# A change to a kernel

A Trainium2 kernel in Tile. Each change is traced through the code before it is run; then its result is given, and at the end why.

## The inputs

From the reference program:

~~~python
D_MODEL = 1024
BATCH = 1
SEQ = 1024
DEPTH = 2
GRID_W = 64
CTX_LEN = 256
N_EVEN = (DEPTH + 1) // 2
N_ODD = DEPTH // 2
D_FF = -(-8 * D_MODEL // (3 * 256)) * 256
RMS_EPS = 1e-6
FOURIER_CH = D_MODEL // 2
FOURIER_GROUPS = 4
FOURIER_GDIM = FOURIER_CH // FOURIER_GROUPS
HY_CH = D_MODEL - FOURIER_CH
HY_ORDER = 2
HY_SHORT = 3
HY_BANDS = 16
HY_EMB = 1 + 2 * HY_BANDS
HY_FILTER_HID = 64
HY_FAST_DECAY = 0.3
HY_SLOW_DECAY = 1.5
HY_DECAY_TARGET = 1e-2
AB_IN = FOURIER_CH + (HY_ORDER + 1) * HY_CH
NA_HEADS = 16
NA_HEAD_DIM = D_MODEL // NA_HEADS
NA_KH_MAX = 8
NA_KW = 16
NA_QCOLS = NA_KW
NA_KCOLS = 2 * NA_KW
kernel_name = "hybrid_fnet_hyena_natten_dit"
_drawn_inputs = setup_inputs
def setup_inputs(seed: int = 0) -> dict:
    key = jax.random.key(seed)
    ks = jax.random.split(key, 26)
    D = D_MODEL
    def nrm(k, shape, s):
        return jax.random.normal(k, shape, jnp.float32) * s
    return {
        "x": nrm(ks[0], (BATCH, SEQ, D), 1.0),
        "c": nrm(ks[1], (BATCH, D), 1.0),
        "ctx": nrm(ks[2], (BATCH, CTX_LEN, D), 1.0),
        "c_ctx": nrm(ks[3], (D,), 1.0),
        "ada_w": nrm(ks[4], (DEPTH, D, 6 * D), 0.5 * D ** -0.5),
        "ada_b": nrm(ks[5], (DEPTH, 6 * D), 0.02),
        "norm1_g": 1.0 + nrm(ks[6], (DEPTH, D), 0.02),
        "norm2_g": 1.0 + nrm(ks[7], (DEPTH, D), 0.02),
        "ffn_w_gate": nrm(ks[8], (DEPTH, D, D_FF), D ** -0.5),
        "ffn_w_up": nrm(ks[9], (DEPTH, D, D_FF), D ** -0.5),
        "ffn_w_down": nrm(ks[10], (DEPTH, D_FF, D), D_FF ** -0.5),
        "ab_w_in": nrm(ks[11], (N_EVEN, D, AB_IN), D ** -0.5),
        "ab_w_out": nrm(ks[12], (N_EVEN, FOURIER_CH + HY_CH, D), D ** -0.5),
        "hy_conv_w": nrm(ks[13], (N_EVEN, HY_SHORT, (HY_ORDER + 1) * HY_CH), HY_SHORT ** -0.5),
        "hy_conv_b": nrm(ks[14], (N_EVEN, (HY_ORDER + 1) * HY_CH), 0.02),
        "hy_f_w1": nrm(ks[15], (N_EVEN, HY_EMB, HY_FILTER_HID), HY_EMB ** -0.5),
        "hy_f_b1": nrm(ks[16], (N_EVEN, HY_FILTER_HID), 0.02),
        "hy_f_freq": 1.0 + nrm(ks[17], (N_EVEN, HY_FILTER_HID), 0.02),
        "hy_f_w2": nrm(ks[18], (N_EVEN, HY_FILTER_HID, HY_FILTER_HID), HY_FILTER_HID ** -0.5),
        "hy_f_b2": nrm(ks[19], (N_EVEN, HY_FILTER_HID), 0.02),
        "hy_f_w3": nrm(ks[20], (N_EVEN, HY_FILTER_HID, 2 * HY_ORDER * HY_CH), HY_FILTER_HID ** -0.5),
        "hy_bias": nrm(ks[21], (N_EVEN, HY_ORDER, HY_CH), 0.5),
        "na_w_qkv": nrm(ks[22], (N_ODD, D, 3 * D), D ** -0.5),
        "na_w_out": nrm(ks[23], (N_ODD, D, D), D ** -0.5),
        "na_rpb": nrm(ks[24], (N_ODD, NA_HEADS, 2 * NA_KH_MAX - 1, 2 * NA_KW - 1), 0.1),
        "final_g": 1.0 + nrm(ks[25], (D,), 0.02),
    }
def setup_inputs(seed=0):
    import zlib
    import numpy as np
    out = dict(_drawn_inputs(seed))
    spreads = {}
    factors = {'norm1_g': 8.0,
     'norm2_g': 6.653,
     'hy_conv_b': 8.0,
     'hy_f_w1': 3.333,
     'hy_f_b1': 8.0,
     'hy_f_freq': 8.0,
     'hy_f_w2': 2.947,
     'hy_f_b2': 8.0,
     'hy_f_w3': 3.165,
     'na_rpb': 8.0,
     'final_g': 2.813}
    for name, (base, spread) in spreads.items():
        noise = np.random.default_rng([zlib.crc32(name.encode()), seed]).standard_normal(out[name].shape)
        drawn = base * np.exp(spread * noise) if base else spread * noise
        out[name] = __import__('jax').numpy.asarray(drawn.astype(out[name].dtype))
    for name, factor in factors.items():
        out[name] = (out[name] * factor).astype(out[name].dtype)
    return out
~~~

## The kernel

This version passes the check below. Parts that the changes do not touch are left out, as marked.

~~~python
import math
from contextlib import ExitStack, nullcontext
import numpy as np
import concourse.bass as bass
import concourse.tile as tile
from concourse import mybir
from concourse.masks import make_identity
F32 = mybir.dt.float32
F32R = mybir.dt.float32r
F16 = mybir.dt.float16
AF = mybir.ActivationFunctionType
ALU = mybir.AluOpType
AX = mybir.AxisListType.X
MUL, ADD, SUB, MAX, MIN = ALU.mult, ALU.add, ALU.subtract, ALU.max, ALU.min
P = 128
D = 1024
KB = D // P
# ... lines 18 to 20 left out
HC = 512
# ... lines 22 to 42 left out
    st = (np.arange(n, dtype=f) * f(1.0 / (n - 1))).astype(f)
# ... lines 44 to 49 left out
def hyena_consts(L):
    f = np.float32
    H = L // 2
    nb = H // P
# ... lines 54 to 131 left out
    for e in (0, 1):
        for j, part in enumerate(_parts16(vf[2 * e][:Q])):
            vfe[:, :, e, j] = part.reshape(nq, P, nb, P).transpose(2, 1, 0, 3)
        for j, part in enumerate(_parts16(vi[2 * e][:, :Q])):
            vie[e, :, :, j] = part.reshape(nb, P, Q)
        i, swap = (1, True) if e == 0 else (3, False)
        for j, part in enumerate(_parts16(halves(vf[i], swap))):
            vfo[:, :, e, j] = part.reshape(nb, P, nb, P).transpose(2, 1, 0, 3)
        for j, part in enumerate(_parts16(halves(vi[i].T, swap).T)):
            vio[:, e, :, :, j] = part.reshape(nb, P, 2, Q).transpose(2, 0, 1, 3)
    vie = vie.reshape(2, 2, nq, P, 2, Q).transpose(1, 3, 0, 2, 4, 5)
    vio = vio[:, ::-1].transpose(0, 3, 1, 2, 4, 5)
    out.update(vfe=vfe.reshape(nb, P, 2 * H), vfo=vfo.reshape(nb, P, 4 * H),
               vke=vie.reshape(2, P, 4 * H), vko=vio.reshape(2, P, 8 * H))
    for k, v in (("vje", vie), ("vjo", vio)):
        out[k] = v.reshape(v.shape[:-1] + (2, P)).transpose(5, 0, 1, 2, 3, 4, 6).reshape(2, 2, P, -1)
# ... lines 148 to 150 left out
    nb = H // P
# ... lines 152 to 156 left out
def make_consts():
# ... lines 158 to 170 left out
    for i, m in enumerate((c, s)):
        for j, part in enumerate(_hilo(m)):
            fc[i, :, j] = part.reshape(4, P, 512)
# ... lines 174 to 183 left out
    for t, L in (("l", LAT), ("c", CTX)):
        g = np.concatenate([np.cos(cc), np.sin(cc)], axis=1) / math.sqrt(L * P)
        h, lo = _hilo(g)
        out["cg_" + t] = np.stack([h, lo])
# ... lines 188 to 193 left out
    out["sgn"] = sg
# ... lines 195 to 198 left out
    out["mask"] = mk
# ... lines 200 to 216 left out
class Builder:
    def __init__(self, ctx, tc, a, out, taps=None, stop=None):
# ... lines 219 to 236 left out
        self.sq = {}
# ... lines 238 to 242 left out
    def follow(self, ins):
        return self.tc.issue_after(ins) if ins is not None else nullcontext()
# ... lines 245 to 247 left out
    def S4(self, dt=F32, w=1024):
        return self.p4.tile([P, w], dt, tag="s4", name=self.nm("s4"))
    def S2(self, dt=F32, w=512):
        return self.p2.tile([P, w], dt, tag="s2", name=self.nm("s2"))
    def G(self, dt=F32, w=512):
        return self.pg.tile([P, w], dt, tag="g", name=self.nm("g"))
# ... lines 254 to 260 left out
    def PS(self):
        self.pk = (self.pk + 1) % self.banks
        return self.PQ() if self.pk >= 6 else self.pp.tile([P, 512], F32, tag="ps", name=self.nm("ps"))
    def PP(self):
        return self.pp.tile([P, 512], F32, tag="ps", name=self.nm("ps"))
    def PQ(self):
        return self.pq.tile([P, 512], F32, tag="pq", name=self.nm("pq"))
    def W(self, tag, name, dt=F32, w=1024):
        return self.pw.tile([P, w], dt, tag=tag, name=self.nm(name), bufs=4 if tag == "ws" else 2)
# ... lines 270 to 273 left out
    def ld(self, out, in_):
        self.last_ld = self.nc.sync.dma_start(out, in_).ins
    def lda(self, out, in_):
        self.nc.scalar.dma_start(out, in_)
    def ldr(self, out, in_):
        self.last_ldr = self.nc.gpsimd.dma_start(out, in_).ins
# ... lines 280 to 284 left out
    def mm(self, o, l, r, st, sp):
        self.last_mm = self.nc.tensor.matmul(o, l, r, start=st, stop=sp).ins
    def split(self, src, hi, lo, pool=False):
        nc = self.nc
        self.last_hi = nc.scalar.copy(hi, src).ins
        eng = nc.gpsimd if pool else nc.vector
        self.last_lo = eng.tensor_tensor(lo, src, hi.bitcast(F32), SUB).ins
    def pair2(self, tags=("wh", "wl")):
        return [self.W(g, n, F32R) for g, n in zip(tags, ("wh", "wl"))]
    def shifted(self, tag, name, w=1024):
        return self.W(tag, name, F32R, SLOT)[:, SHIFT:SHIFT + w]
    def pair1(self):
        return self.shifted("wh", "wh"), self.shifted("wl", "wl")
    def pair3(self):
        self.p3 = (self.p3 + 1) % 4
        tags = ("ws", "ws") if self.p3 % 2 == 0 else ("wh", "wl")
        return [self.shifted(g, n) for g, n in zip(tags, ("wh", "wl"))]
    def weights(self, src, w=1024, cut=False, keep=None, wide=False, load=None, sums=None):
        st = self.S4() if wide else self.W("ws", "ws")
        if keep:
            hi, lo = keep
        else:
            hi, lo = self.pair3() if wide == 3 else self.pair1() if wide == 2 else self.pair2()
        (load or self.ld)(st.rearrange("p (n k) -> p n k", n=cut) if cut else st[:, :w], src)
        self.split(st[:, :w], hi[:, :w], lo[:, :w])
        if sums is not None:
            self.nc.scalar.activation(self.T(mybir.dt.bfloat16, w), st[:, :w], AF.Abs, accum_out=sums)
        return hi, lo
    def mat(self, w, dt=F32R):
        self.mk ^= 1
        return self.W(("wh", "wl")[self.mk], "mat", dt, w)
    def cmat(self, w, src, view=None, small=False, shift=False):
# ... lines 317 to 321 left out
        st = self.W("ws", "cs", F16, w)
# ... lines 323 to 330 left out
    def cmat2(self, src, shift=False):
        st = self.W("ws", "cs", F16, 2048)
# ... lines 333 to 341 left out
            out.append(m)
        return out
    def cast(self, w, src):
        self.mj = (self.mj + 1) % 4
        m = self.W(("wh", "ws", "wl", "ws")[self.mj], "mat", F32R, w)
        self.ldr(m, src)
        return m
# ... lines 349 to 355 stand in the diff
        self.ldr(m, src)
        return m
    def lin(self, wh, wl, off, ks, x, pcs, view=lambda x: x):
        acc = {pc: self.PS() for pc in pcs}
        n = len(ks)
        for i, kb in enumerate(ks):
            sl = slice(off + i * P, off + (i + 1) * P)
            for w, part in ((wh, 0), (wh, 1), (wl, 0)):
                for pc in pcs:
                    self.mm(acc[pc][:, :WID[pc]], w[:, sl], view(x.ap(part, kb, pc)),
# ... lines 366 to 393 left out
    def setup(self):
        nc, a = self.nc, self.a
        self.ident = self.C(P)
        make_identity(nc, self.ident)
        self.ones = self.C(P)
        nc.vector.memset(self.ones, 1.0)
        self.eps = self.C(1)
        nc.vector.memset(self.eps, EPS)
        self.mask = self.C(4)
        self.gs = self.C(40)
        self.ada = {(l, c): self.C(48) for l in (0, 1) for c in (0, 1)}
        self.adab = self.C(96)
    def setup_late(self):
        a = self.a
        self.ld(self.mask, a["mask"])
        self.ld(self.gs, a["gs"])
        self.ld(self.adab, a["ada_b"])
    def ada_first(self):
        nc, a = self.nc, self.a
        cond = self.C(16)
# ... lines 414 to 428 stand in the diff
                nc.vector.tensor_tensor(t[:, sl], col[:, 0:16].rearrange("p (n c) -> p c n", c=2)[:, c],
# ... lines 430 to 447 stand in the diff
            t = self.S4() if wide else None
            t = [t[:, :512], t[:, 512:]] if wide else [self.S2(), self.S2()]
            for j, x in enumerate(t):
                self.ld(x, self.a[nme][:, j * 512:(j + 1) * 512].partition_broadcast(P))
                if act:
                    self.nc.scalar.activation(x, x, AF.Silu)
            self.cond.append(t)
    def ada_group(self, l, m, conds, where):
        nc, a = self.nc, self.a
        def load(nb):
            if where == "ws":
                t = self.W("ws", "ws")
                self.ld(t, a["ada_w"][l, nb])
                return [t[:, :512], t[:, 512:]]
            t = self.mat(1024, F32) if where == "mat" else self.S4()
            (self.ld if where == "mat" else self.ldr)(t, a["ada_w"][l, nb])
# ... lines 464 to 466 left out
        for nb in range(m * 8, m * 8 + 8):
# ... lines 468 to 472 left out
    def ada_block(self, l, nb, st, conds):
        for c in reversed(conds):
            half = self.pt.tile([P, 2], F32, tag="ah", name=self.nm("ah"))
            init = self.adab[:, l * 48 + nb:l * 48 + nb + 1]
            for j in (0, 1):
                o = st[j] if c == 0 else self.T()
                to = self.ada[(l, c)][:, nb:nb + 1] if j else half[:, 0:1]
                self.nc.vector.tensor_tensor_reduce(o, st[j], self.cond[c][j], 1.0, init, MUL, ADD, to)
                init = to
    def ada_done(self, l, m, conds):
        sl = slice(m * 8, m * 8 + 8)
        for c in conds:
            t = self.ada[(l, c)]
            if m in (1, 4):
                g = (0 if m == 1 else 2) + l
                self.nc.vector.scalar_tensor_tensor(t[:, sl], t[:, sl], 1.0, self.gs[:, g * 8:g * 8 + 8],
                                                    op0=ADD, op1=MUL)
    def ada_stream(self, groups, n):
# ... lines 491 to 497 left out
        for k in range(0, n, 3):
            with self.follow(self.last_hi):
                for t, b in zip(own, blocks[k:k + 3]):
                    self.lda(t, self.a["ada_w"][b[0], b[2]])
# ... lines 502 to 506 left out
        for k, b in enumerate(blocks[n:]):
            t = own[k % 3]
            with self.follow(self.last_ldr):
                self.ldr(t, self.a["ada_w"][b[0], b[2]])
# ... lines 511 to 517 left out
    def ada_col(self, l, pc, m, b):
        return self.ada[(l, 1 if pc == 2 else 0)][:, m * 8 + b:m * 8 + b + 1]
    def square(self, x, b, pc):
# ... lines 521 to 524 left out
        if pc not in self.sq:
            self.sq[pc] = [t[:, :w]]
        else:
            acc = self.sq[pc][0]
# ... lines 529 to 531 left out
    def rms_sum(self, pc, accs=None, c0=0):
        n = WID[pc] // P
        accs = accs or self.sq.pop(pc)
        ps = self.PS() if self.banks == 8 else self.PQ()
# ... lines 536 to 540 left out
    def rms_root(self, ps, n):
        nc = self.nc
        c = self.pt.tile([P, 16], F32, tag="st", name=self.nm("st"))
        nc.scalar.activation(c[:, :n], ps[:, :2 * n].rearrange("p (n k) -> p n k", k=2)[:, :, 0], AF.Sqrt,
                             scale=1.0 / D, bias=self.eps)
        self.last_rec = nc.vector.reciprocal(c[:, :n], c[:, :n]).ins
        return c
    def rms_end(self, pc, c, copy=True):
# ... lines 549 to 551 left out
        for j in range(w // P):
            self.last_mul = nc.scalar.mul(t[:, j * P:(j + 1) * P], self.ident, c[:, j:j + 1]).ins
        ps = self.PS() if self.banks == 8 else self.PQ()
# ... lines 555 to 572 left out
        for pc, r in zip(pcs, self.rms(pcs)):
            for b in range(KB):
                self.norm_block({b: h.ap(0, b, pc)}, b, pc, l, m, act, r)
    def first_norm(self, u):
        nc, a = self.nc, self.a
        V = nc.vector
        rows = {}
# ... lines 580 to 587 stand in the diff
            if k % 2:
                with self.follow(self.sin):
                    nc.scalar.activation(t, rows[i], AF.Square, accum_out=sq[:, i:i + 1])
            else:
                with self.follow(self.clamp):
                    V.tensor_tensor_reduce(t, rows[i], rows[i], 1.0, 0.0, MUL, ADD, sq[:, i:i + 1])
        nc.scalar.activation(sq, sq, AF.Sqrt, scale=1.0 / D, bias=self.eps)
        V.reciprocal(sq, sq)
        for k, i in enumerate(order):
            if k % 2:
                nc.scalar.mul(rows[i], rows[i], sq[:, i:i + 1])
            else:
                V.tensor_scalar(rows[i], rows[i], sq[:, i:i + 1], None, op0=MUL)
        yield
        for pc in PCS:
# ... lines 603 to 605 left out
            for b in range(KB):
# ... lines 607 to 611 left out
                for j in range(n):
                    nc.tensor.transpose(ps[:, c0 + j * P:c0 + j * P + P],
                                        rows[OFF.get(pc, LAT) // P + j][:, b * P:b * P + P], self.ident)
# ... lines 615 to 622 left out
    def filter_mlp(self):
# ... lines 624 to 634 left out
        for layer, w in enumerate((w1, w2)):
# ... lines 636 to 646 left out
            self.clamp = nc.vector.tensor_scalar(s, s, 3.1415925, -3.1415925, op0=MIN, op1=MAX).ins
            self.sin = nc.scalar.activation(s, s, AF.Sin).ins
# ... lines 649 to 651 left out
        self.tap("mlp", x)
        self.ta, self.tb = {}, {}
        for sq, c0, cw in (("l", 0, 512), ("c", 512, 128)):
            ta, tb = self.S2(F32R, cw), self.S2(F32R, cw)
            cs = slice(c0, c0 + cw)
            nc.scalar.copy(ta[0:64], x[0:64, cs])
            nc.vector.tensor_tensor(ta[64:128], x[0:64, cs], ta[0:64].bitcast(F32), SUB)
# ... lines 659 to 668 stand in the diff
        self.frg, self.rn, self.kap = {}, {}, {}
    def filter_raw(self, sq, raws, os=(0, 1)):
        nc, a = self.nc, self.a
        nb = 4 if sq == "l" else 1
        w3, st = {}, {}
# ... lines 674 to 680 stand in the diff
                ws.append(self.S2())
                self.ld(ws[-1], a["win_" + sq][todo.pop(0)])
        yield
        for o in os:
            for eo, op in ((0, ADD), (1, SUB)):
                t = self.T()
                (nc.vector if sq == "l" else nc.gpsimd).tensor_tensor(t, st[(o, 0)], st[(o, 1)], op)
                hi, lo = (self.S2(F32R), self.S2(F32R)) if sq == "l" else (self.G(F32R), self.G(F32R))
                self.split(t, hi, lo)
                w3[(o, eo)] = (hi, lo)
        load()
        yield
        for b in range(nb):
            for s, lh in ((0, self.ta[sq]), (1, self.tb[sq])):
                w = ws.pop(0)
                load()
                for o in os:
                    for eo in (0, 1):
                        ps = self.PS()
                        l = lh[:, b * P:(b + 1) * P]
                        self.mm(ps, l, w3[(o, eo)][0], True, False)
                        self.mm(ps, l, w3[(o, eo)][1], False, True)
                        if sq == "l" and (eo == 0 or b == 3):
# ... lines 704 to 706 left out
                        elif sq == "l" and eo:
                            t = self.S2() if s and b < 2 else self.G()
# ... lines 709 to 713 left out
    def filter_sum(self, sq, o, raw):
        nc, a = self.nc, self.a
        nb = 4 if sq == "l" else 1
        if sq == "l":
# ... lines 718 to 736 left out
        ps = self.PS()
# ... lines 738 to 740 left out
        if sq == "l":
            tp = self.PP()
# ... lines 743 to 752 left out
        self.rn[(sq, o)], self.kap[(sq, o)] = rn, kap
        if sq == "c":
            nc.vector.scalar_tensor_tensor(kap, nrm, 0.5, self.skip[:, o * 4:o * 4 + 4], op0=MUL, op1=MUL)
    def spectrum_c(self, o, raw):
# ... lines 757 to 762 left out
        m0, m1 = self.mask[:, 0:1], self.mask[:, 1:2]
        alt, one = self.alt[:, 2:4], self.alt[0:1, 0:2]
        def operands():
            for i in range(4):
# ... lines 767 to 784 left out
                self.ldr(mt, a["ff_c"][i, 0])
# ... lines 786 to 790 left out
        for i in range(4):
# ... lines 792 to 796 left out
            if i == 0:
                for j, x in enumerate((xh, xl)):
                    self.mm(fpi[0:2, :], alt, x, j == 0, False)
# ... lines 800 to 805 left out
            if i == 0:
                for j in (0, 1):
                    self.mm(fpi[0:2, :], one, fh[j][0:1, :], False, j == 1)
                    self.mm(acc, self.sgn[0:1, 256:384], fh[j][0:1, :], False, j == 1)
            if ("c", o, cls, 0) not in self.frg:
                self.frg[("c", o, cls, 0)] = self.DR([3 if cls == 0 else 2, P, HC])
# ... lines 812 to 821 left out
    def spectrum_l(self, o, raw, tot):
# ... lines 823 to 826 left out
        m0, m1, m2 = (self.mask[:, k:k + 1] for k in range(3))
# ... lines 828 to 881 left out
        for i in classes:
            cls, eo = i % 2, i // 2
            kept = []
            for p in (0, 1):
# ... lines 886 to 888 left out
                for k in (0, 1):
                    xh, xl, mt = ready.pop(0)
                    if i + p == 0:
                        for j, x in enumerate((xh, xl)):
                            self.mm(fpi[0:2, :], self.alt[:, 4 * k:4 * k + 2], x, k + j == 0, False)
# ... lines 894 to 902 left out
                if i + p == 0:
                    for j in (0, 1):
                        self.mm(fpi[0:2, :], self.alt[0:1, 0:2], fh[j][0:1, :], False, j == 1)
                        for f in (0, 1):
                            self.mm(accs[f], self.sgn[0:1, f * P:f * P + P], fh[j][0:1, :], False, j == 1)
                for f in (0, 1):
                    fb = 2 * p + f
                    if eo:
                        self.frg[("l", o, cls, fb)] = self.DR([3 if cls + fb == 0 else 2, P, HC])
# ... lines 912 to 943 left out
    def in_proj(self, u, norm, fill, four, conv):
# ... lines 945 to 970 left out
                scaled(i // 4)
            yield
        def kept(nb, pc, acc):
            w = WID[pc]
            t = self.S2(F32, w)
            nc.scalar.copy(t, acc[:, :w])
# ... lines 977 to 983 stand in the diff
        for pc in PCS:
            accs = [self.PS(), self.PS()]
            for kb in range(KB):
                next(norm, None)
                for r, (wh, wl) in enumerate(pairs):
                    for w, part in ((wh, 0), (wh, 1), (wl, 0)):
                        self.mm(accs[r][:, :WID[pc]], w[:, kb * P:kb * P + P], u.ap(part, kb, pc),
                                kb == 0 and w is wh and part == 0, kb == KB - 1 and w is wl)
            for r in (0, 1):
                p01[r][pc] = kept(r, pc, accs[r])
        next(front)
        self.p01 = [p01[0][0], p01[0][1]]
        next(front)
        work = filled(0)
        for i, nb in enumerate(order[2:], 2):
            wh, wl = self.weights(a["w_in"][nb])
            acc = {pc: self.PS() for pc in PCS}
            for kb in range(KB):
                for w, part in ((wh, 0), (wh, 1), (wl, 0)):
                    for pc in PCS:
                        self.mm(acc[pc][:, :WID[pc]], w[:, kb * P:kb * P + P], u.ap(part, kb, pc),
                                kb == 0 and w is wh and part == 0, kb == KB - 1 and w is wl)
                next(work, None)
                if i == 2 and kb == 3:
                    for _ in work:
# ... lines 1009 to 1053 left out
    def forward_c(self, o):
# ... lines 1055 to 1057 left out
        PS = self.PS if o == 0 else self.PQ
        if o == 0:
            ms = [self.S2(F32R), self.S2(F32R)]
            for i in range(4):
                self.ldr(ms[i // 2][:, i % 2 * 256:i % 2 * 256 + 256], a["vf_c"][i, 0])
        for j in (0, 1):
            ps = PS()
            for cb in range(4):
                nc.tensor.transpose(ps[:, cb * P:(cb + 1) * P], ab[cb][:, j * P:(j + 1) * P], self.ident)
# ... lines 1067 to 1103 left out
    def combine_l(self, o, cls, fb, spec, F, fr2):
# ... lines 1105 to 1110 left out
        if fr2 is not None:
            nc.vector.tensor_tensor(t1[:, :512], s, F[:, 512:], MUL)
            last = nc.vector.tensor_tensor(t1[:, 512:], s, fr2, MUL).ins
        else:
            last = nc.vector.tensor_tensor(two(t1), both(s), two(F)[:, ::-1], MUL).ins
        nc.gpsimd.tensor_tensor(t0[:, :512], t0[:, :512], t1[:, :512], SUB)
        nc.gpsimd.tensor_tensor(t0[:, 512:], t0[:, 512:], t1[:, 512:], ADD)
        self.parts(last)
        self.sums_due = (o, cls, fb, t0)
    def parts(self, after=None):
# ... lines 1121 to 1129 left out
    def turned(self):
        nc = self.nc
        self.tr = []
        for j in range(8):
            ps = self.PS()
            for cb in range(4):
                last = nc.tensor.transpose(ps[:, cb * P:(cb + 1) * P], self.ab["l"][cb][:, j * P:(j + 1) * P], self.ident)
            self.after_turned = last.ins
# ... lines 1138 to 1141 left out
    def gate_rows(self, pc):
        self.xrow, self.xrev = [], []
        for cb in range(4):
            x = self.G()
# ... lines 1146 to 1152 left out
    def turn_x(self, k):
        pc, rev, j = k // 4, k // 2 % 2, k % 2
        ps = self.PQ()
        for cb in range(4):
            x = (self.xrev if rev else self.xrow)[cb][:, j * P:j * P + P]
            with self.follow(self.after_turned):
                self.nc.tensor.transpose(ps[:, cb * P:(cb + 1) * P], x, self.ident)
# ... lines 1160 to 1162 left out
    def unit(self, o, fb, cls, bank=None, wide=False):
# ... lines 1164 to 1176 left out
        F = self.S4()
# ... lines 1178 to 1201 left out
    def inverse_first(self, ahead):
# ... lines 1203 to 1205 left out
        for j in (0, 1):
# ... lines 1207 to 1232 left out
            w0, w1 = self.G(), self.G()
# ... lines 1234 to 1240 left out
            def sums(x0, x1, y0, y1, op, t, ka, kb):
# ... lines 1242 to 1245 left out
                for src, k in ((t, ka), (x0, kb)):
# ... lines 1247 to 1253 left out
    def inverse_last(self, y, fl):
# ... lines 1255 to 1265 left out
        for r in (0, 1):
# ... lines 1267 to 1286 left out
            for cb in range(4):
# ... lines 1288 to 1294 left out
                t = self.G() if r == 0 else self.T()
# ... lines 1296 to 1370 left out
        for k, (src, w) in enumerate(((pe, H), (po, H), (pm, P))):
# ... lines 1372 to 1375 left out
    def channels(self, prs, cg, nb, PS):
        outs = []
        both = [self.S2(F32R), self.S2(F32R)] if nb == 1 else None
        for k, (src, off, nbk) in enumerate(((prs[0], 0, nb), (prs[1], 128, nb), (prs[2], 0, 1))):
            dh, dl = [t[:, k * P:k * P + P] for t in both] if both else (self.S2(F32R, nbk * P), self.S2(F32R, nbk * P))
            for b0 in range(0, nbk, 2):
                bs = range(b0, min(b0 + 2, nbk))
                ps = PS()
                for b in bs:
                    o = ps[:, (b - b0) * 256:(b - b0) * 256 + 256]
                    sl = slice(b * P, (b + 1) * P)
                    self.mm(o, src[0][:, sl], cg[:, :256], True, False)
                    self.mm(o, src[1][:, sl], cg[:, :256], False, False)
                    self.mm(o, src[0][:, sl], cg[:, 256:], False, True)
                n = len(bs)
                v = ps.rearrange("p (b c) -> p b c", c=256)[:, :n, off:off + P]
                dv = [t[:, b0 * P:(b0 + n) * P].rearrange("p (b c) -> p b c", c=P) for t in (dh, dl)]
                self.split(v, dv[0], dv[1])
            outs.append((dh, dl))
# ... lines 1395 to 1402 stand in the diff
    def middle(self, cgf, q, qn, mid, PS):
        nc = self.nc
        nc.vector.tensor_tensor(q, q, qn, SUB)
        ps = PS()
        self.mm(ps[:, 0:4], cgf, q, True, True)
        nc.vector.tensor_copy(mid, ps[:, 0:4])
    def fourier_front(self):
        cg, cgf, q, qn, self.mid = self.fourier_load("l")
# ... lines 1411 to 1413 left out
        for g in range(4):
            new = self.folded(*self.p01, 512, q[:, g:g + 1], qn[:, g:g + 1], self.nc.gpsimd)
            yield
            if prs is not None:
                yield from self.fourier_send(prs, cg, g - 1)
            prs = new
        yield from self.fourier_send(prs, cg, 3)
        self.middle(cgf, q, qn, self.mid, self.PS)
    def fourier_send(self, prs, cg, g):
        c = 0
        for parts in self.channels(prs, cg, 4, self.PS):
            for t in parts:
                w = t.shape[1]
                self.ldr(self.fd[g][:, c:c + w], t.bitcast(F32))
# ... lines 1428 to 1442 left out
    def fourier_l(self, y):
# ... lines 1444 to 1450 left out
        def load_mats(i):
            for b in range(4):
                m = self.S4(F32R)
                self.ldr(m[:, :512], a["fc_l"][i, b, 0])
                self.ldr(m[:, 512:], a["fc_l"][i, b, 1])
# ... lines 1456 to 1462 left out
        for g in range(4):
            ae, ao, am = ops.pop(g)
            ye, yo = self.PP(), self.PP()
# ... lines 1466 to 1494 left out
    def fourier_c(self, y):
        nc, a = self.nc, self.a
        cg, cgf, q, qn, mid = self.fourier_load("c")
        mats = {}
        for i in range(3):
            m = self.S2(F32R)
            self.ldr(m[:, :256], a["fc_c"][i, 0])
            self.ldr(m[:, 256:], a["fc_c"][i, 1])
            mats[i] = m
        raws, prs, opd, got = [], {}, {}, {}
        for k in range(7):
# ... lines 1506 to 1520 left out
            if 0 <= k - 1 < 4:
                opd[k - 1] = self.channels(prs.pop(k - 1), cg, 1, self.PS)
# ... lines 1523 to 1533 left out
    def out_proj(self, wname, y, groups, h, l, m, after, fill, ada):
# ... lines 1535 to 1539 left out
        def fetch():
            next(ada, None)
            if todo:
                g, k, nb = todo.pop(0)
                if k < 2:
                    ready.append(self.weights(a[wname][nb:nb + 2, :, k * 512:k * 512 + 512].rearrange("n p k -> p n k"),
                                              1024, 2))
                else:
                    ready.append(self.weights(a[wname][nb]))
# ... lines 1549 to 1554 left out
        for g, pcs in enumerate(groups):
# ... lines 1556 to 1591 left out
            for _ in ada:
# ... lines 1593 to 1641 left out
        st = [self.S4() for _ in range(2)]
# ... lines 1643 to 1680 left out
        st = self.W("ws", "ws")
# ... lines 1682 to 1760 left out
    def wino_first_row(self, src, wide, key=None):
# ... lines 1762 to 1774 left out
    def wino_weights(self, src, done=None, half=None, key=None):
        nc = self.nc
        st = []
# ... lines 1778 to 1828 left out
        def snap(ps, tile=tile):
# ... lines 1830 to 1866 left out
    def ffn(self, l, u, h, hs, second, after, keep=None, begun={}):
# ... lines 1868 to 1898 left out
        if u is not None:
            self.wsc["here"] = wsums
            for fb in range(NFB):
# ... lines 1902 to 1914 left out
                last = lo
# ... lines 1916 to 2042 left out
    def down(self, l, bops, sops, hidc, hs, h, todo, after, keep, ds):
# ... lines 2044 to 2083 left out
        def evict(acc, r, j, pc, final):
# ... lines 2085 to 2093 left out
            elif final and j < 3:
                x = self.TK()
                nc.scalar.activation(x[:, :n], t, AF.Square)
                sq = self.sq[1][0][:, c0:c0 + n]
# ... lines 2098 to 2113 left out
        ready, mark = [], (None, None, None)
        for p, (ak, bk, r, pc, final) in enumerate(seq):
            acc = sets[p % 2]
            late = []
            for i in range(n2):
# ... lines 2119 to 2128 left out
                if p == 6 and i == n2 - 1:
                    mark = self.last_ld, self.last_hi, self.last_lo
# ... lines 2131 to 2141 left out
            for q in (3, 4) if l == 1 and p == 6 else (pc,):
# ... lines 2143 to 2154 left out
                elif q == 4:
                    last = after(q)
# ... lines 2157 to 2197 left out
    def values(self, u):
# ... lines 2199 to 2201 left out
        for tbs in ((0, 1, 2, 3), (4, 5, 6, 7, 8, 9)):
            for ch in range(2):
                acc = {tb: self.PS() for tb in tbs}
                for kp in range(4):
                    wh, wl = self.weights16(a["wv"][ch, kp], self.wsc["v"][0])
                    with self.follow(self.end if kp == 0 else None):
                        for tb in tbs:
                            pc, off = (2, (tb - 8) * P) if tb >= 8 else (tb // 4, (tb % 4) * P)
                            for j in (0, 1):
                                kb = 2 * kp + j
# ... lines 2212 to 2237 left out
    def attn_prep(self, pr, u):
# ... lines 2239 to 2242 left out
        def lin(wh, wl, pc, acc, view=lambda x: x):
# ... lines 2244 to 2292 left out
        for pc in (0, 1):
# ... lines 2294 to 2299 left out
            for hd in (0, 1):
# ... lines 2301 to 2305 left out
                for t in (qh, ql):
                    self.ldr(t[other].bitcast(F32), t[own].bitcast(F32))
# ... lines 2308 to 2319 left out
    def attention(self, u, fill):
        self.prep = {}
        self.held = True
        self.bias_mark = self.last_ld
# ... lines 2324 to 2326 left out
        mark = last = None
# ... lines 2328 to 2331 left out
        for k in range(64 + ahead):
# ... lines 2333 to 2335 left out
            for stage in range(3):
                i = k - ahead - stage
                if 0 <= i < 64:
                    with self.follow(mark):
                        next(items[i], None)
                    last = self.last_mm
                while done < (k * 3 + stage + 5) * n / 24:
                    with self.follow(last):
                        done += next(prep)
                    mark = self.last_mm
# ... lines 2346 to 2351 left out
    def attn_item(self, head, hd, hf, c0, qs, kk, kc, vt, osb, out, cross):
# ... lines 2353 to 2356 left out
        if c0:
            t = self.W("ws", "bias", F32, 768)
            self.ld(t.rearrange("p (i k) -> p i k", i=2), a["bias"][head, hf, c0:c0 + 2].rearrange("i p k -> p i k"))
            bias = [t[:, :384], t[:, 384:]]
        else:
            bias = [self.G(F32, 384), self.G(F32, 384)]
# ... lines 2363 to 2379 left out
        st = self.pt.tile([P, 16], F32, tag="st", name=self.nm("st"))
# ... lines 2381 to 2397 left out
        for k, src, n in turns:
            ps = self.PS()
            for j in range(n):
                nc.tensor.transpose(ps[:, j * P:(j + 1) * P], src[:, j * P:(j + 1) * P], self.ident)
# ... lines 2402 to 2433 left out
    def attn_out(self, pr, hf, osb):
        nc = self.nc
        ps = self.PS()
        for c in range(4):
            nc.tensor.transpose(ps[:, c * P:(c + 1) * P], osb[:, c * P:(c + 1) * P], self.ident)
        oh, ol = self.S2(F32R), self.S2(F32R)
        nc.scalar.mul(oh, ps, self.vsi)
        nc.vector.scalar_tensor_tensor(ol, ps, self.vsi, oh.bitcast(F32), op0=MUL, op1=SUB)
        self.ldr(self.od[pr][0][:, hf * 512:hf * 512 + 512], oh.bitcast(F32))
        self.ldr(self.od[pr][1][:, hf * 512:hf * 512 + 512], ol.bitcast(F32))
# ... lines 2444 to 2462 left out
    def run(self):
        nc, a = self.nc, self.a
        self.setup()
        raws = {sq: ({}, {}) for sq in ("l", "c")}
# ... lines 2467 to 2472 left out
            for _ in g:
                pass
        u = Act()
        ng = self.first_norm(u)
        mlp = self.filter_mlp()
        ada1 = self.ada_first()
# ... lines 2479 to 2489 stand in the diff
            next(gens[0])
            yield
            for o in (0, 1):
                tot = self.filter_sum("l", o, raws["l"][o])
                for k, _ in enumerate(gens[o]):
                    if k > 1 and k % 2 == 0:
# ... lines 2496 to 2502 left out
        ada = self.late_groups((2, 3), "ws")
# ... lines 2504 to 2517 left out
        self.in_proj(u, ng, ((long, (1, 2, 4, 5, 5, 5, 5, 5, 6, 0)), (filt, (0,) * 9 + (3, 3, 3, 3, 2)),
                             (ada, (0,) * 5 + (1, 1, 2, 1, 2, 1, 2, 1, 2, 1, 2))), fc, cc)
# ... lines 2520 to 2523 left out
        drain(ada)
# ... lines 2525 to 2568 left out
        def spill(h, hs, pcs):
            for pc in pcs:
                for b in range(KB):
                    self.ldr(hs[b][:, pc * 512:pc * 512 + WID[pc]], h.ap(0, b, pc))
# ... lines 2573 to 2615 left out
        for i, _ in enumerate(self.values(u1)):
            for _ in range((2, 2, 2, 1, 1, 1, 1, 1)[i] if i < 8 else 0):
                next(self.last, None)
# ... lines 2619 to 2629 left out
        ad = self.ada[(1, 0)]
        nc.vector.tensor_scalar(ad[:, 40:48], ad[:, 40:48], self.wsc[(1, 1)][1], None, op0=MUL)
        h2, o, h4 = Act(), Act(), Act()
        def load_o(b, pcs, load=None):
            for part in (0, 1):
# ... lines 2635 to 2638 left out
                for pc in pcs:
                    (load or self.ldr)(o.ap(part, b, pc).bitcast(F32), self.od[b][part][:, pc * 512:pc * 512 + 512])
# ... lines 2641 to 2643 left out
        def load_h2(nb, pc):
            t = self.S2()
            self.ldr(t, hd[nb][:, pc * 512:pc * 512 + 512])
# ... lines 2647 to 2650 left out
        def first_part(pc):
            for nb in range(KB):
                with self.follow(self.last_mul if pc and nb > 1 else None):
                    wh, wl = self.weights(a["w_out2"][nb, :, :768], 768, load=None if pc else self.ldr)
# ... lines 2655 to 2657 left out
                for kb in range(6):
                    if pc == 0 and nb == 0:
                        load_o(kb, (0,), self.ld)
                        yield 1
                    if pc == 0 and nb == 4 + kb // 3:
                        load_o(kb, (1,), self.ld)
                    if kb == 2:
# ... lines 2665 to 2668 left out
                    for w, part in ((wh, 0), (wh, 1), (wl, 0)):
                        self.mm(acc, w[:, kb * P:(kb + 1) * P], by_row(o.ap(part, kb, pc)),
                                kb == 0 and w is wh and part == 0, kb == 5 and w is wl)
# ... lines 2672 to 2676 left out
        def last_part(pc):
            for i in (0, 1):
                wh, wl = self.weights(a["w_out2"][4 * i:4 * i + 4, :, 768:].rearrange("n p k -> p n k"), 1024, 4)
# ... lines 2680 to 2695 left out
        def scale_out(pc, r):
            w = WID[pc]
            n = 512 // w
            for b0 in range(0, KB, n):
                t = self.G()
                for j in range(n):
                    b = b0 + j
                    nc.vector.scalar_tensor_tensor(t[:, j * w:(j + 1) * w], h4.ap(0, b, pc), self.gs[:, 32 + b:33 + b],
                                                   r[:, :w], op0=MUL, op1=MUL)
                (self.ldr if pc == 0 or b0 % 4 else self.ld)(
# ... lines 2706 to 2709 left out
        def after4(pc):
# ... lines 2711 to 2716 left out
            sq = self.TK()
            nc.scalar.activation(sq[:, c0:c0 + 256], h4.ap(0, KB - 1, pc), AF.Square)
            c = self.rms_begin(pc, [self.sq[1][0], sq], c0)
# ... lines 2720 to 2726 left out
            for b in range(KB):
                j = b % 2
                mul = nc.scalar.mul(ts[b // 2][:, j * 256:j * 256 + 256], h4.ap(0, b, pc), self.gs[:, 32 + b:33 + b]).ins
# ... lines 2730 to 2735 left out
        begun = {(0, 0): self.wino_begin(1, 0, 0, self.G)}
# ... lines 2737 to 2742 left out
        begun[(1, 0)] = self.wino_begin(1, 1, 0, self.G, self.TK)
        begun[(1, 1)] = self.wino_begin(1, 1, 1, self.TK, self.S2)
        begun[(2, 0)] = self.wino_begin(1, 2, 0, self.G, self.S2)
        self.ffn(1, None, h4, hs1, self.wino_second(h2, 1, 3, r1), after4, begun=begun)
def host_layout(i):
    f = {k: np.asarray(v) for k, v in i.items()}
    o = {}
    o["x_t"] = f["x"][0].T.reshape(KB, P, LAT)
    o["ctx_t"] = f["ctx"][0].T.reshape(4, 2, P, CTX).transpose(0, 2, 1, 3).reshape(4, P, 512)
# ... lines 2752 to 2758 stand in the diff
    gs = np.concatenate([f["norm1_g"].reshape(16, P), f["norm2_g"].reshape(16, P), f["final_g"].reshape(8, P)])
    o["gs"] = gs.T
    def wblk(w):
        k, n = w.shape
        return w.reshape(k // P, P, n // P, P).transpose(2, 1, 0, 3).reshape(n // P, P, k)
    o["w_in"] = wblk(f["ab_w_in"][0])
# ... lines 2765 to 2768 left out
    o["down"] = f["ffn_w_down"].reshape(2, NFB, P, 2, 512).transpose(0, 1, 3, 2, 4)
    qkv = f["na_w_qkv"][0]
    o["wq"] = wblk(qkv[:, :D])
    o["wk"] = wblk(qkv[:, D:2 * D])
    o["wv"] = qkv[:, 2 * D:].reshape(4, 2, P, 2, 512).transpose(3, 0, 2, 1, 4).reshape(2, 4, P, 1024)
# ... lines 2774 to 2780 left out
    o["w3"] = np.concatenate([f["hy_f_w3"][0]] * 2, axis=0)
    cw = np.concatenate([f["hy_conv_w"][0], f["hy_conv_b"]], axis=0)
    o["conv"] = cw.reshape(4, 12, P).transpose(2, 0, 1).reshape(P, 48)
    o["skip"] = f["hy_bias"][0].reshape(8, P).T
    o["skiprow"] = f["hy_bias"][0].reshape(2, HC)
    rpb = f["na_rpb"][0]
    bias = np.full((16, 2, 4, P, 384), NEG, np.float32)
    for hf in range(2):
        for r in range(8):
            row = 8 * hf + r
            rs = min(max(row - 4, 0), 8)
            for c in range(4):
                for w in range(16):
                    qc = 16 * c + w
                    ws = min(max(qc - 8, 0), 48)
                    for kr in range(rs, rs + 8):
                        c0 = (kr - 4 * hf) * 32 + ws - KSTART[c]
                        dc = ws - qc + 15
                        bias[:, hf, c, r * 16 + w, c0:c0 + 16] = rpb[:, kr - row + 7, dc:dc + 16]
    o["bias"] = bias
    return {k: _f32(v) for k, v in o.items()}
def kernel(**inputs):
# ... lines 2803 to 2817 left out
    return np.ascontiguousarray(got.reshape(D, LAT).T).reshape(1, LAT, D)
~~~

## The check

Each version is built for the chip and then run in the instruction-level simulator with its race detector on. The run must end, and the outputs must be finite and agree with the reference within bounds. A version can fail by a data race, a semaphore race, a deadlock, NaN or inf, wrong values, a read of memory that it has not written, or a refusal by the build. The simulator fills memory that was never written with NaN and refuses most reads of bytes that still belong to an earlier tile. Tile gives a tile its slot at its first write; tiles of one tag take their slots in the order in which the code first writes them, while other ready work may be reordered; a deadlock over slots is found when the kernel is built. The race detector takes semaphore waits and drains, with what follows from them, as order. Queue order serves between TensorE's matmuls and transposes, except in the row-tile case below; on another engine it does not order a compute instruction's write after an earlier compute instruction's read, whatever the distance. It also counts as data races, when nothing orders them, two engines on one PSUM bank and 32-partition quadrant, reads included; two matmuls from different row tiles of one tiling mode into one bank and quadrant; and two Pool instructions in which different Q7 cores both read or both write the same 16 partitions, the cores being counted from each operand's start partition. A wait on an engine's compute instruction covers its earlier compute instructions. Most reads of SBUF or PSUM bytes last written under another tensor's name are refused, padding included.

## Change 1, to the kernel above

~~~diff
--- before.py
+++ after.py
@@ -349,7 +349,8 @@
     def cast2(self, src):
         m = [self.TK(F32R), self.TK(F32R)]
         for k, t in enumerate(m):
-            self.ldr(t, src[:, k * 512:k * 512 + 512])
+            with self.follow(self.fence):
+                self.ldr(t, src[:, k * 512:k * 512 + 512])
         return m
     def cast4(self, src):
         m = self.S4(F32R)
@@ -414,15 +415,7 @@
         self.ld(cond, a["cond"])
         nc.scalar.activation(cond, cond, AF.Silu)
         yield
-        def columns(m, ps):
-            col = self.PS()
-            for j in (0, 1):
-                row = self.G()
-                nc.vector.tensor_copy(row[0:2, :], ps[j][0:2, :])
-                for k in range(4):
-                    nb = 4 * j + k
-                    with self.follow(last):
-                        self.mm(col[:, 2 * nb:2 * nb + 2], row[0:2, k * P:(k + 1) * P], self.ident[0:2, 0:2], True, True)
+        def columns(m, col):
             sl = slice(m * 8, m * 8 + 8)
             for c in (0, 1):
                 t = self.ada[(0, c)]
@@ -430,18 +423,22 @@
                                         self.adab[:, sl], ADD)
                 if m == 1:
                     nc.vector.scalar_tensor_tensor(t[:, sl], t[:, sl], 1.0, self.gs[:, 0:8], op0=ADD, op1=MUL)
-        ps = {}
         for m in (1, 0):
-            ps[m] = [self.PP(), self.PP()]
-            for kb in range(KB):
-                w = self.W("ws", "ws") if m == 0 and kb > KB - 3 else self.S4()
-                self.ldr(w, a["ada_k"][m, kb])
-                for j in (0, 1):
-                    last = nc.tensor.matmul(ps[m][j][0:2, :], cond[:, 2 * kb:2 * kb + 2], w[:, j * 512:(j + 1) * 512],
-                                            start=kb == 0, stop=kb == KB - 1).ins
-                yield
-        for m in (1, 0):
-            columns(m, ps[m])
+            col = self.PS()
+            for nb in range(8):
+                w = self.S4()
+                with self.follow(self.last_ld):
+                    self.ld(w, a["ada_k"][m * 8 + nb])
+                self.ada_ld = self.last_ld
+                for kb in range(KB):
+                    self.mm(col[:, 2 * nb:2 * nb + 2], w[:, kb * P:kb * P + P], cond[:, 2 * kb:2 * kb + 2],
+                            kb == 0, kb == KB - 1)
+                if nb < 7:
+                    yield
+            columns(m, col)
+            yield
+        mark = self.G()
+        self.fence = nc.gpsimd.tensor_copy(mark[:, 0:1], self.ada[(0, 0)][:, 0:1]).ins
     def load_cond(self, conds=(0, 1), wide=True, act=True):
         self.cond = []
         for nme in [("c", "c_ctx")[i] for i in conds]:
@@ -580,8 +577,9 @@
         order = (8, 9, 0, 1, 2, 3, 4, 5, 6, 7)
         for i in order:
             rows[i] = self.S4()
-            self.ld(rows[i], a["x_row"][i])
-        yield
+            with self.follow(self.last_ld):
+                self.ld(rows[i], a["x_row"][i])
+            yield
         sq = self.C(10)
         for k, i in enumerate(order):
             t = self.T(mybir.dt.bfloat16, 1024)
@@ -659,10 +657,13 @@
             nc.scalar.copy(tb[64:128], x[64:128, cs])
             nc.vector.tensor_tensor(tb[0:64], x[64:128, cs], tb[64:128].bitcast(F32), SUB)
             self.ta[sq], self.tb[sq] = ta, tb
+    def late_tables(self):
+        a = self.a
         self.sgn = self.S2(F32R)
-        self.ldr(self.sgn, a["sgn"][:, :512])
         self.alt = self.C(6, F32R)
-        self.ldr(self.alt, a["sgn"][:, 512:518])
+        with self.follow(self.fence):
+            self.ldr(self.sgn, a["sgn"][:, :512])
+            self.ldr(self.alt, a["sgn"][:, 512:518])
         self.skip = self.C(8)
         self.ld(self.skip, a["skip"])
         self.taps0 = {}
@@ -674,7 +675,8 @@
         for o in os:
             for j in (0, 1):
                 st[(o, j)] = self.S2()
-                self.ld(st[(o, j)], a["w3"][:, (2 * j + o) * HC:(2 * j + o + 1) * HC])
+                with self.follow(self.ada_ld):
+                    self.ld(st[(o, j)], a["w3"][:, (2 * j + o) * HC:(2 * j + o + 1) * HC])
         ws, todo = [], [(b, s) for b in range(nb) for s in (0, 1)]
         def load():
             if todo:
@@ -977,7 +979,7 @@
             if pc == 2:
                 self.ld(self.pd[nb], t)
             return t
-        pairs = [self.weights(a["w_in"][nb]) for nb in (0, 1)]
+        pairs = self.first_pairs
         p01 = [{}, {}]
         for _ in range(4):
             next(norm)
@@ -1395,8 +1397,9 @@
         return outs
     def fourier_load(self, sq):
         cg = self.S2(F32R)
-        self.ldr(cg[:, :256], self.a["cg_" + sq][0])
-        self.ldr(cg[:, 256:], self.a["cg_" + sq][1])
+        with self.follow(self.fence):
+            self.ldr(cg[:, :256], self.a["cg_" + sq][0])
+            self.ldr(cg[:, 256:], self.a["cg_" + sq][1])
         cgf = self.S2(F32, P)
         self.ld(cgf, self.a["cgf_" + sq])
         return cg, cgf, self.C(4), self.C(4), self.C(4)
@@ -2479,11 +2482,16 @@
         self.held = True
         next(ada1)
         next(mlp)
-        self.setup_late()
-        next(ng)
-        next(mlp)
         drain(mlp)
+        for k in range(12):
+            next(ada1)
+            if k < 10:
+                next(ng)
+            if k == 10:
+                self.setup_late()
+        self.first_pairs = [self.weights(a["w_in"][nb]) for nb in (0, 1)]
         drain(ada1)
+        self.late_tables()
         next(ng)
         def filters():
             gens = [self.filter_raw("l", raws["l"], (o,)) for o in (0, 1)]
@@ -2752,7 +2760,7 @@
     o["x_row"] = np.concatenate([f["x"][0], f["ctx"][0]]).reshape(10, P, D)
     o["c"] = f["c"].reshape(1, D)
     o["c_ctx"] = f["c_ctx"].reshape(1, D)
-    o["ada_k"] = f["ada_w"][0, :, :2 * D].reshape(KB, P, 2, D).transpose(2, 0, 1, 3)
+    o["ada_k"] = f["ada_w"][0, :, :2 * D].reshape(KB, P, 16, P).transpose(2, 1, 0, 3).reshape(16, P, D)
     o["cond"] = np.stack([f["c"].reshape(KB, P), f["c_ctx"].reshape(KB, P)], axis=1).transpose(2, 0, 1).reshape(P, 16)
     o["ada_w"] = f["ada_w"].transpose(0, 2, 1).reshape(2, 48, P, D)
     o["ada_b"] = f["ada_b"].reshape(96, P).T
~~~

### Trace

1. The diff in order.
   - `cast2`: two gpsimd loads into TK tiles now sit under `follow(self.fence)`.
   - `ada_first`, `columns`: the row copies and the small transposing matmuls go. `columns` now takes a finished PSUM tile `col` (tag "ps" or "pq").
   - `ada_first`, loop: 16 S4 weight tiles come from `a["ada_k"][m * 8 + nb]` on the sync queue. Each feeds 8 matmuls into two columns of `col`, and yields are placed anew. `mark` (tag "g") and `self.fence` are new.
   - `first_norm`: one yield per row load, loads under `follow(self.last_ld)`.
   - `filter_mlp`: the tail with `sgn`, `alt`, `skip`, `taps0` moves to `late_tables`.
   - `filter_raw`: `w3` loads follow `self.ada_ld`.
   - `in_proj`: takes `self.first_pairs`.
   - `fourier_load`: `cg` loads follow the fence.
   - `run`: a new interleave of generators, with `setup_late()` at `k == 10`.
   - `host_layout`: `ada_k` becomes `[16, P, D]`.

2. Host layout. `ada_w[0, :, :2 * D]` is 1024 x 2048, reshaped to (8, 128, 16, 128) and transposed by (2, 1, 0, 3) to (16, 128, 8, 128). Block `nb`, partition p, column `kb*128+c` therefore holds weight row `kb*128+p`, output `nb*128+c`. The matmul takes `w[:, kb * P:kb * P + P]` as stationary, [128 K, 128 M], and `cond[:, 2 * kb:2 * kb + 2]` as moving, [128, 2]. Output is [128, 2] at columns `2*nb`. For m=1, nb=7 this is block 15, columns 14:16. `columns` reads `col[:, 0:16]` as "p (n c) -> p c n". The indices agree.

3. Do eight groups in one bank spoil each other? Each group opens with start at kb=0 and closes at kb=7 before the next opens. The Trainium skill's PSUM page says that the first matmul of a group clears written bits of the whole bank but leaves data. Groups 0 to 6 are already complete when group 7 clears, so their sums stay. No group is interleaved with another inside this bank, and that is what closes the matter.

4. `self.ada_ld` and `self.last_ld`: the first `next(ada1)` performs `self.ld(cond, a["cond"])`, so `last_ld` exists. `ada_ld` is set at the first weight load, before any `filter_raw` runs. `self.fence` is set at the end of `ada_first`, reached by `drain(ada1)`, and `late_tables()` stands after it. `fourier_load` is reached from later work. These names are bound in time on the printed lines.

5. Is the fence operand legal? `nc.gpsimd.tensor_copy(mark[:, 0:1], self.ada[(0, 0)][:, 0:1])` has a G tile and a C tile, used elsewhere as SBUF tiles, so Pool touches no PSUM. Column 0 of `ada[(0, 0)]` is written by `columns(0, col)` just before. Legal.

6. Row loads. `first_norm` now yields after each of ten rows. `next(ng)` runs for k = 0 to 9, taking exactly those ten. The `next(ng)` after `late_tables()` enters the squares, where `self.sin` and `self.clamp` are needed; `drain(mlp)` has already set them. The count matches the old position at the yield before `for pc in PCS`.

7. Run `ada1` by hand. The first `next(ada1)` stops at the yield after the Silu. Then the loop `for k in range(12)`:
   - k=0: m=1, nb=0: load, 8 matmuls, `if nb < 7: yield`.
   - k=1 to 6: nb=1 to 6, the same, each stopping at the yield.
   - k=7: nb=7 does not yield inside the loop. Control falls to `columns(1, col)`, then the yield.
   - k=8 to 11: m=0, nb=0 to 3.
   - `drain(ada1)`: m=0, nb=4 to 7, `columns(0, col)`, the fence.

8. What does `columns(1, col)` read at k=7? Its `tensor_tensor` adds `self.adab[:, sl]` with `sl = slice(8, 16)`. Then, as m == 1, `scalar_tensor_tensor` multiplies by `self.gs[:, 0:8]`. Who writes those? `setup` only makes them: `self.gs = self.C(40)` and `self.adab = self.C(96)`, with no memset or load. Their writers are `self.ld(self.gs, a["gs"])` and `self.ld(self.adab, a["ada_b"])` in `setup_late`.

9. Is `setup_late` earlier by another call? The old code called it directly after `next(mlp)`, and its columns ran only in `drain(ada1)`. That direct call is removed. The sole call in the changed region is under `if k == 10`, three trips after k=7. The lines before it (`setup()`, the first `next(ada1)`, the MLP) have no printed load of `gs` or `adab`. `filter_mlp` has elided parts, but the printed loader of these tiles is `setup_late` alone.

10. Could the scheduler move the loads ahead of the reads? Dependencies are recorded as instructions are traced. The VectorE read is traced first, so the later DMA is a write after that read and must stay behind it. The reads at k=7 therefore meet bytes which no instruction has written, on every schedule. For m=0 the loads at k=10 precede `columns(0, col)` in the drain, so that half is sound.

11. Remaining places. `first_pairs` takes both "wh" and both "wl" slots before `in_proj`; the lines between (2504 to 2517) are left out, so no deadlock can be shown. `alt`, `sgn` and `skip` are written in `late_tables` before the filter sum and spectrum code that uses them. The S4 weights share slots with ten held rows, as the old `ada_k` tiles did once those rows were loaded. The slot count is on a left-out line.

12. Weighing. The certain fault is the read of `adab[:, 8:16]` and `gs[:, 0:8]` at k=7, ahead of their only loads at k=10. It lies near the start of the kernel and depends on no timing. NaN in the scales would be only its consequence, and a build refusal over a tile with no write yet is a lesser possibility. The forecast is a failure by reading memory never written.

Verdict before the run: it reads memory that it has not written, or goes out of bounds (chance of passing: 4 in 100).

### Result

The version read memory that it had not written, or went out of bounds.

~~~text
RuntimeError: Attempt to read data for sbuf tensor c_19_101 (id: 16) accessed memory that's uninitialized
~~~

## Trying a fix

Steps 7 to 10 found this fault. The message names an SBUF tensor `c_19_101` (id: 16), likely the `adab` tile, which `columns(1, col)` reads first at k=7. A repair must trace `setup_late()` before that trip; k=6 does so and keeps the interleave.

~~~diff
--- before.py
+++ after.py
@@ -2488,5 +2488,5 @@
             if k < 10:
                 next(ng)
-            if k == 10:
+            if k == 6:
                 self.setup_late()
         self.first_pairs = [self.weights(a["w_in"][nb]) for nb in (0, 1)]
~~~

At k=6 the three loads of `mask`, `gs` and `adab` are traced, and at k=7 `columns(1, col)` reads `gs` and `adab` with recorded dependencies. They need no new tile. The remaining risk is a second fault in parts that the first run never reached. Passing is more likely than not. Chance of passing: 77 in 100.

The patched version passed the check.

The pass confirms that loads of `gs` and `adab` traced at k=6 serve the reads at k=7; the patched version was not run on a chip. It cures the fault: the reads now wait for their data. Only the later issue of three loads is given up. "A repair must trace `setup_late()` before that trip" is too strong: `columns(1, col)` could instead be called after the k=10 trip. That the tensor is `adab` rests on left-out naming lines.

## Why change 1 failed

A tile needs a write traced before its read, since Tile takes dependencies from the order of the code; the check's rule on unwritten memory refuses most such reads otherwise, this one included. Before the change, `self.setup_late()` stood ahead of `drain(ada1)`, which ran both `columns` calls. A chip would be harmed too: the m=1 columns of layer 0 would be formed from whatever SBUF held, with nothing making the read wait for the DMA.

The trace in hindsight. Steps 7 to 10 decided it, and they hold. Step 11 left slots open for `first_pairs` and S4, on left-out lines. The patched version keeps both uses and passed, so neither blocks the build or the run. Step 12's alternative of a build refusal is settled: the failing version was built, and the simulator stopped it. Step 3's one-bank grouping also stands in the patched version.

To carry over. When a change moves a setup call into a loop that steps generators, count on which trip each generator first reads the tiles which that call loads; a missing yield on the last block can bring the read into the same trip as the last matmuls.
